# A change to a kernel

A Trainium2 kernel in raw Bass. Each change is traced through the code before it is run; then its result is given, and at the end why.

## The inputs

From the reference program:

~~~python
D_MODEL = 2048
BATCH = 1
SEQ = 256
DEPTH = 1
CHUNK = 64
D_MIX = D_MODEL
D_LRU = D_MIX // 2
N_LRU_HEADS = 8
LRU_HEAD_DIM = D_LRU // N_LRU_HEADS
D_SC = D_MIX - D_LRU
N_SC_GROUPS = 16
SC_GROUP_DIM = D_SC // N_SC_GROUPS
LRU_CONV_W = 4
SC_CONV_W = 3
RG_C = 8.0
D_FF = 5632
EPS = 1e-6
D_IN = 2 * D_LRU + 3 * D_SC
kernel_name = "hybrid_rglru_shortconv_macaron_block"
_drawn_inputs = setup_inputs
def setup_inputs(seed: int = 0) -> dict:
    key = jax.random.key(seed)
    ks = jax.random.split(key, 32)
    f32 = jnp.float32
    def nrm(k, shape, fan_in):
        return jax.random.normal(k, shape, f32) * (fan_in ** -0.5)
    def gain(k, shape):
        return 1.0 + 0.05 * jax.random.normal(k, shape, f32)
    L = DEPTH
    u = jax.random.uniform(ks[20], (L, D_LRU), f32, 0.9, 0.999)
    a0 = u ** (1.0 / RG_C)
    lam = jnp.log(a0) - jnp.log1p(-a0)
    return {
        "x": jax.random.normal(ks[0], (BATCH, SEQ, D_MODEL), f32),
        "ffn1_pre_g": gain(ks[1], (L, D_MODEL)),
        "ffn1_w_gate": nrm(ks[2], (L, D_MODEL, D_FF), D_MODEL),
        "ffn1_w_up": nrm(ks[3], (L, D_MODEL, D_FF), D_MODEL),
        "ffn1_w_down": nrm(ks[4], (L, D_FF, D_MODEL), D_FF),
        "ffn1_post_g": gain(ks[5], (L, D_MODEL)),
        "mix_pre_g": gain(ks[6], (L, D_MODEL)),
        "w_in": nrm(ks[7], (L, D_MODEL, D_IN), D_MODEL),
        "lru_conv_w": nrm(ks[8], (L, LRU_CONV_W, D_LRU), LRU_CONV_W),
        "lru_conv_b": 0.01 * jax.random.normal(ks[9], (L, D_LRU), f32),
        "lru_w_r": nrm(ks[10], (L, N_LRU_HEADS, LRU_HEAD_DIM, LRU_HEAD_DIM), LRU_HEAD_DIM),
        "lru_b_r": 0.01 * jax.random.normal(ks[11], (L, N_LRU_HEADS, LRU_HEAD_DIM), f32),
        "lru_w_i": nrm(ks[12], (L, N_LRU_HEADS, LRU_HEAD_DIM, LRU_HEAD_DIM), LRU_HEAD_DIM),
        "lru_b_i": 0.01 * jax.random.normal(ks[13], (L, N_LRU_HEADS, LRU_HEAD_DIM), f32),
        "lru_lambda": lam,
        "sc_conv_w": nrm(ks[14], (L, SC_CONV_W, D_SC), SC_CONV_W),
        "w_out": nrm(ks[15], (L, D_MIX, D_MODEL), D_MIX),
        "mix_post_g": gain(ks[16], (L, D_MODEL)),
        "ffn2_pre_g": gain(ks[17], (L, D_MODEL)),
        "ffn2_w_gate": nrm(ks[18], (L, D_MODEL, D_FF), D_MODEL),
        "ffn2_w_up": nrm(ks[19], (L, D_MODEL, D_FF), D_MODEL),
        "ffn2_w_down": nrm(ks[21], (L, D_FF, D_MODEL), D_FF),
        "ffn2_post_g": gain(ks[22], (L, D_MODEL)),
    }
def setup_inputs(seed=0):
    import zlib
    import numpy as np
    out = dict(_drawn_inputs(seed))
    spreads = {}
    factors = {'lru_conv_b': 3.309, 'lru_b_r': 64.0, 'lru_b_i': 52.549, 'ffn2_post_g': 3.577}
    for name, (base, spread) in spreads.items():
        noise = np.random.default_rng([zlib.crc32(name.encode()), seed]).standard_normal(out[name].shape)
        drawn = base * np.exp(spread * noise) if base else spread * noise
        out[name] = __import__('jax').numpy.asarray(drawn.astype(out[name].dtype))
    for name, factor in factors.items():
        out[name] = (out[name] * factor).astype(out[name].dtype)
    return out
~~~

## The kernel

This version passes the check below. Parts that the changes do not touch are left out, as marked.

~~~python
import concourse.bass as bass
from concourse import mybir
from contextlib import ExitStack
import math
P = 128
TOK = 2
W = 512
GK = 2
SLOTS = 4
EPS = 1e-6
def hybrid_block_kernel(nc, x, f1_pre, f1_wg, f1_wu, f1_wd, f1_post, mix_pre, w_in, conv_w, conv_b,
                        w_r, b_r, w_i, b_i, lam, sc_w, w_out, mix_post, f2_pre, f2_wg, f2_wu, f2_wd,
# ... lines 13 to 16 left out
    D, F = f1_wg.shape[1], f1_wg.shape[2]
    DIN = w_in.shape[2]
    DL = lam.shape[1]
    HEADS = w_r.shape[1]
    TAPS_A, TAPS_B = conv_w.shape[1], sc_w.shape[1]
    T = TOK * P
    KD, KF = D // P, F // P
    MC = W // P
# ... lines 25 to 27 left out
    GP, GF = KD // GK, KF // GK
# ... lines 29 to 37 left out
    before, uses, last_use, count = [], [], [None] * SLOTS, [0] * SLOTS
# ... lines 39 to 62 left out
    SEVEN = [(2, 4, 6)] + [(0, 2, 3, 4, 6)] * (HALVES - 1)
# ... lines 64 to 93 left out
    DS = tuple(g for g, k in enumerate(KK) if k % 2 == 0 and (SLOTS + 2 if g < GF else SLOTS) <= k < GF - 2)
    ND, NF_D = len(DS), (GF - 2 - SLOTS) // 2
# ... lines 96 to 108 left out
    with ctx:
# ... lines 110 to 117 left out
        xT_hi = sb("xT_hi", [P, KD, T], f32r)
        xT_lo = sb("xT_lo", [P, KD, T], f32r)
# ... lines 120 to 125 left out
        NB = 2 * KD + (TAPS_A + 4 + TAPS_B) * HEADS
        small_a = sb("small_a", [KD, P])
        small_b = sb("small_b", [NB, P])
        cst = sb("cst", [P, KD + NB])
# ... lines 130 to 135 left out
        soft = sb("soft", [P, 5, HEADS])
# ... lines 137 to 216 left out
        ps = ctx.enter_context(nc.psum_tensor("ps", [P, 8 * W], f32))
        XP, HD = 4, 6
        def bank(n, width=W, start=0):
            if isinstance(n, int):
                return ps[:, n * W + start:n * W + start + width]
            return ps[:, ds(n * W + start, width)]
        def columns(n, width=W):
            return slice(n * width, n * width + width) if isinstance(n, int) else ds(n * width, width)
        def part(t):
            return slice(t * P, t * P + P)
# ... lines 227 to 248 left out
        blk_lo = sem("blk_lo")
# ... lines 250 to 261 left out
        lam_neg = sem("lam_neg")
        lam_sig = sem("lam_sig")
# ... lines 264 to 360 left out
        BLOCKS = [(0, 0), (0, 1), (1, 0), (1, 1), (0, 2), (0, 3), (1, 2), (1, 3)]
        NBLK = len(BLOCKS)
        CONV_W, CONV_B, B_R, B_I, LAM, SC_W = (
            3 * KD + HEADS * n for n in (0, TAPS_A, TAPS_A + 1, TAPS_A + 2, TAPS_A + 3, TAPS_A + 4))
        HI_FIRST = ("split:0 hi:0 split:1 hi:1 split:2 split:3 hi:2 hi:3 split:4 hi:4 split:5 hi:5 "
                    "split:6 split:7 hi:6 hi:7")
        LO_FIRST = HI_FIRST.replace("hi", "lo")
        HI = ("square:0 split:0 hi:0 split:1 split:2 square:1 hi:1 split:3 hi:2 hi:3 split:4 hi:4 "
              "split:5 hi:5 split:6 split:7 hi:6 hi:7")
        LO = ("part:0 part:1 post:0 update:0 update:1 split:0 lo:0 split:1 post:1 split:2 update:2 lo:1 update:3 "
              "lo:2 update:4 lo:3 bank:0 update:5 split:4 lo:4 bank:1 update:6 lo:5 split:6 "
              "update:7 split:7 lo:6 lo:7")
        POOL_SPLITS = ((), (3, 5), (3, 5))
        def order(steps):
            return [(what, int(n)) for what, n in (step.split(":") for step in steps.split())]
        PHASE = ("up1", "in", "up2")
        Z = [(kind, jc) for kinds in (("gate", "lru"), ("c", "x", "b")) for jc in range(JC) for kind in kinds]
        Z_COL = {kind: n * DL for n, kind in enumerate(("lru", "gate", "b", "c", "x"))}
        NZ = len(Z)
        Z_SCALE = {(q + 1, 3 if q else 5): q for q in range(NZ)}
        Z_TAKE = {(q + 2, 0): q for q in range(NZ - 1)}
# ... lines 382 to 387 left out
        def _(sync):
# ... lines 389 to 393 left out
            def load_gain(g, first=0, end=D):
                sync.dma_start(gpost[:, first:end], g[:, first:end].broadcast_to([P, end - first])).then_inc(gpost_in, 16)
            def load_small_b():
                row = 0
                for a, n in ((mix_pre[0].rearrange("(k p) -> k p", p=P), KD), (f2_pre[0].rearrange("(k p) -> k p", p=P), KD)):
# ... lines 399 to 406 left out
            def load_chunk(pl, w, c, js):
                for j in js:
                    load(pl, j, w[:, GK * j:GK * j + GK, columns(c)])
            def ffn(f):
# ... lines 411 to 419 left out
                for j in range(GP):
                    load_chunk(Place(up + GP), w_up, 0, [j])
                    if f == 1 and j == 3:
                        sync.wait_ge(resid_new, 2 * NBLK)
# ... lines 424 to 429 left out
                for g in range(NU):
# ... lines 431 to 444 left out
                    else:
                        sync.dma_start(b.rearrange("p (k n) c -> p k (n c)", k=GK),
                                       w_down[:, k:k + GK, first:first + 2 * W]).then_inc(d_full[g % 4], 16)
# ... lines 448 to 461 left out
            def load_half(f, w, q):
                it, c = q
                for p in range(GP):
                    if c == 0 and p < 4:
# ... lines 466 to 468 left out
                        elif p == 0:
                            sync.wait_ge(blk_sq, NBLK * (2 * f + 1))
# ... lines 471 to 477 left out
                    if seven(q, p):
# ... lines 479 to 483 left out
                        sync.dma_start(raw_u[:, B12], w[:, GK * p + 1, cols(1, 1)]).then_inc(pair_raw[p], 16)
                    if q[1] or p >= 4:
                        sync.wait_ge(unit_used, unit_count(f, q, p - 4))
                    if seven(q, p):
                        sync.dma_start(raw_u[:, B21:B22 + 1].rearrange("p n c -> p (n c)"),
                                       w[:, GK * p, cols(0, 2)]).then_inc(unit_raw[p % 4], 16)
                        sync.dma_start(raw_u[:, B11], w[:, GK * p + 1, cols(0, 1)]).then_inc(unit_raw[p % 4], 16)
                    else:
                        sync.dma_start(raw_u.rearrange("p (k n) c -> p k (n c)", k=GK),
                                       w[:, GK * p:GK * p + GK, cols(0, 2)]).then_inc(unit_raw[p % 4], 16)
# ... lines 494 to 496 left out
            for q, (kind, jc) in enumerate(Z):
                for j in range(GP):
# ... lines 499 to 502 left out
                    elif (q, j) == (3, 0):
# ... lines 504 to 510 left out
            for n in range(TOK * NC):
                t, c = n // NC, n % NC
                sync.wait_ge(resid_new, 2 * NBLK + n + 1)
# ... lines 514 to 516 left out
        def _(pool):
# ... lines 518 to 523 left out
            def splits(r):
                pl = Place(starts[PHASE[r]])
                for j in POOL_SPLITS[r]:
                    pool.wait_ge(hi_ready, pl.count(j))
                    pool.wait_ge(lo_ready, pl.count(j - 1))
                    s = pl.slot(j)
                    pool.tensor_tensor(w_lo[:, s], raw[:, s], w_hi[:, s].bitcast(f32), ALU.subtract
                                       ).then_inc(lo_ready, 1)
            def pre(r):
                pool.wait_ge(mean_pre, r + 1)
                pool.tensor_tensor(rstd[:, 1, :], mean[:, 1, :], power[:], ALU.pow).then_inc(rstd_pre, 1)
            def forms(f):
                for k, (t, c) in enumerate(BLOCKS):
                    pool.wait_ge(blk_lo, NBLK * 2 * f + k + 1)
                    tiles = slice(MC * c, MC * c + MC)
                    pool.tensor_tensor(x32[:, tiles, part(t)], xT_hi[:, tiles, part(t)].bitcast(f32),
                                       xT_lo[:, tiles, part(t)].bitcast(f32), ALU.add).then_inc(x32_done, 1)
                pool.wait_ge(x32_done, NBLK * (f + 1))
                def form(name, p):
                    return xf32[:, FORM[p, name]:FORM_END:6, 1]
                def tile(p, k, t):
                    return x32[:, 2 * p + k:KD:4, part(t)]
                base = NF * f
                pool.tensor_tensor(form("D1", 0), tile(0, 1, 0), tile(0, 1, 1), ALU.subtract).then_inc(form_sum, 1)
                pool.tensor_tensor(xf32[:, FORM[0, "D2"], 1], x32[:, 0, part(0)], x32[:, 0, part(1)], ALU.subtract
                                   ).then_inc(form_sum, 1)
                pool.tensor_tensor(form("D1", 1), tile(1, 1, 0), tile(1, 1, 1), ALU.subtract).then_inc(form_sum, 1)
                pre(2 * f)
                pool.tensor_tensor(form("D2", 1), tile(1, 0, 0), tile(1, 0, 1), ALU.subtract).then_inc(form_sum, 1)
                pool.tensor_tensor(form("S1", 0), tile(0, 1, 1), tile(0, 0, 1), ALU.add).then_inc(form_sum, 1)
                pool.wait_ge(form_sum, base + 5)
                pool.tensor_tensor(form("S2", 0), form("S1", 0), tile(0, 1, 0), ALU.subtract).then_inc(form_sum, 1)
                pair_sum(f, 0, 2)
            def pair_sum(f, q, p):
                first = W + 2 * W * (q // 2)
                pool.wait_ge(pair_raw[p], pair_count(f, (0, q), p))
                pool.dma_start(unit(u_raw, p)[:, B12], ffn_w[f][q % 2][:, GK * p + 1, first:first + W],
# ... lines 561 to 568 left out
            def second_lo(f, q):
                b, lo, hi = unit(u_raw, 1), unit(u_lo, 1), unit(u_hi, 1)
                pool.wait_ge(unit_hi, unit_count(f, (0, q), 1))
                pool.wait_ge(t_lo_done, seven_count(f, (0, q), 0))
                pool.tensor_tensor(lo[:, 0:2], b[:, 0:2], hi[:, 0:2].bitcast(f32), ALU.subtract)
                pool.tensor_tensor(lo[:, 2:4], b[:, 2:4], hi[:, 2:4].bitcast(f32), ALU.subtract).then_inc(pool_lo, 1)
# ... lines 575 to 594 left out
        def _(act):
            sc = nc.scalar
            act.dma_start(small_a[:], f1_pre[0].rearrange("(k p) -> k p", p=P)).then_inc(small_a_in, 16)
            act.wait_ge(pool_set, 1)
            sc.activation(act_g[:, 0, 0:1], power[:, 0:1], ACT.Copy).then_inc(table_in, 1)
            act.wait_ge(table_in, 1)
            def split(pl, j):
# ... lines 602 to 605 left out
                sc.copy(w_hi[:, s], raw[:, s]).then_inc(hi_ready, 1)
# ... lines 607 to 614 left out
            def last_square(d, t):
                if t == 0:
                    act.wait_ge(tok0_done, (1, 1 + NC, 2 + NC)[d])
                else:
                    act.wait_ge(w_used, starts[("in", "up2", "end")[d]])
# ... lines 620 to 628 left out
            def block_hi(r, k):
                t, c = BLOCKS[k]
                act.wait_ge(blk_xp, NBLK * r + k + 1)
                for m in range(MC):
                    f = MC * c + m
                    ins = sc.activation(xT_hi[:, f, part(t)], bank(2 * c + t, P, m * P), ACT.Copy,
                                        scale=cst[:, r * KD + f:r * KD + f + 1])
                ins.then_inc(blk_hi, 1)
            def block_squares(r, j):
                for k in (2 * j, 2 * j + 1):
                    t, c = BLOCKS[k]
                    if r:
                        act.wait_ge(resid_new, NBLK * (r - 1) + k + 1)
                    if k or r:
                        act.wait_ge(blk_sq, NBLK * r + k)
                    sc.activation(act_g[:, t], resid[:, t, columns(c)], ACT.Square,
                                  accum_out=sums[:, 1, t, c:c + 1]).then_inc(blk_sq, 1)
            def hand_over(r):
                pl = Place(starts[PHASE[r]])
                act.wait_ge(cst_ready, min(r, 1) + 1)
                for what, n in order(HI_FIRST if r == 0 else HI):
                    if what == "split":
                        split(pl, n)
                    elif what == "hi":
# ... lines 653 to 655 left out
            def hidden_copy(f, r, src, first, t):
                act.wait_ge(hid_xp, r)
                tiles = slice(first, first + MC) if isinstance(first, int) else ds(first, MC)
                sc.copy(hT32[:, tiles, part(t)], bank(src).rearrange("p (m q) -> p m q", q=P)).then_inc(hT_out, 1)
            def pair_copy(f, q, n, src=XB):
# ... lines 661 to 664 left out
                first = MC * (1 + 2 * i + k)
                if not isinstance(it, int):
                    r, first = it * (TURN * TOK) + r, it * (TURN * MC) + first
                hidden_copy(f, r, src, first, t)
            def form_hi_of(f, *ns):
                for n in ns:
                    act.wait_ge(form_sum, NF * f + n + 1)
                    sc.copy(xf[:, FORMS[n], 0], xf32[:, FORMS[n], 1]).then_inc(form_hi, 1)
            FORMS_AT = {GP + 5: (0, 1), GP + 6: (2,), GP + 7: (3,)}
            def first_chunks(f):
                pl = Place(starts[f"up{f + 1}"])
                for j in range(GP, 2 * GP):
                    if j < GP + 4:
                        block_squares(2 * f, j - GP)
                    if f == 0 and j == GP + 6:
                        act.wait_ge(lam_neg, 1)
                        sc.activation(soft[:, 1], soft[:, 0], ACT.Sigmoid).then_inc(lam_sig, 1)
                    split(pl, j)
                    form_hi_of(f, *FORMS_AT.get(j, ()))
                act.wait_ge(w_used, pl.count(GP - 1))
                act.wait_ge(rstd_pre, 1 + 2 * f)
                for t in range(TOK):
                    sc.activation(act_g[:, t], bank(t), ACT.Silu, scale=rstd[:, 1, t:t + 1]).then_inc(silu_done, 1)
                half_hi(f, (0, 0), 0)
                form_hi_of(f, 4, 5, 6)
                half_hi(f, (0, 0), 1)
            def half_hi(f, q, p):
# ... lines 692 to 696 left out
                sc.copy(unit(u_hi, p), unit(u_raw, p)).then_inc(unit_hi, 1)
            def sums_hi(f, q, p):
# ... lines 699 to 702 left out
                sc.copy(t_hi[u][:], tsum[:, u]).then_inc(t_hi_done, 1)
            def m1_copy(f, q):
# ... lines 705 to 708 left out
                elif c % 2 == 0:
# ... lines 710 to 712 left out
                sc.copy(product(q, 0), bank(M1)).then_inc(m1_out, 1)
            def half_copy(f, q, n):
                if q[1] == 0 and n < TOK:
                    hidden_copy(f, ROUNDS * f + n + 1, XB, 0, n)
                elif q[1] and q[1] % 2 == 0:
# ... lines 718 to 754 left out
            def hidden_hi(f, b):
# ... lines 756 to 758 left out
                sc.copy(hT_hi[:, tiles], hT32[:, tiles]).then_inc(hT_hi_done, 1)
# ... lines 760 to 768 left out
            def ffn(f):
# ... lines 770 to 804 left out
                down_hi(f, GF)
                down_hi(f, GF + 1)
                for c in range(2):
                    for t in range(TOK):
                        act.wait_ge(rest_added, TOK * NC * f + TOK * c + t + 1)
                        bank_square(c, t, kept(c))
                down_hi(f, GF + 2)
                down_hi(f, GF + 3)
                for g in DS[ND - NF_D:]:
                    down_sums_hi(f, g)
                    if g < NU - 1:
                        down_hi(f, g + 1)
                        down_hi(f, g + 2)
                last = Place(down)
                for j in range(SLOTS):
                    split(last, j)
                first_sum_out(f, 1)
                for j in range(SLOTS, 2 * SLOTS):
                    split(last, j)
                act.wait_ge(rest_ready, 8 * (f + 1))
                for c in range(2):
                    act.wait_ge(fg_done, TOK * NC * 2 * f + TOK * (c + 1))
                    for t in range(TOK):
                        sc.copy(bank(2 * c + t), kept(c)[:, t]).then_inc(kept_out, 1)
# ... lines 829 to 832 left out
            def first_sum_out(f, pair):
# ... lines 834 to 837 left out
                sc.copy(rest_of[pair][:, 0, 0], d_bank(GF * pair, N1)).then_inc(n1_out, 1)
            def form_hi_of_down(f, n, late=False):
                act.wait_ge(d_form, 8 * f + 4 * late + n + 1)
                sc.copy(xg[:, D_FORMS[late], n, 0], xg32[:, D_FORMS[late], n, 1]).then_inc(d_form_hi, 1)
            def down_hi(f, p):
# ... lines 843 to 846 left out
                elif p in DS:
                    act.wait_ge(*d_pair_sum(f, p))
                sc.copy(d_hi[n][:], d_raw[n][:]).then_inc(d_hi_done, 1)
            def down_sums_hi(f, p):
# ... lines 851 to 853 left out
                sc.copy(dsum_hi[:], dsum[:]).then_inc(dsum_hi_done, 1)
# ... lines 855 to 863 left out
            def z_take(q):
# ... lines 865 to 868 left out
                for h in range(2):
                    src = bank(XP + h).rearrange("p (m q) -> p m q", q=T)
                    dst = slice(2 * h, 2 * h + 2)
                    if kind == "gate":
                        sc.activation(gl[jc][:, dst], src, ACT.Gelu_apprx_tanh).then_inc(z_taken, 1)
                    elif kind == "lru":
                        sc.copy(xpad[:, dst, pad:], src).then_inc(z_taken, 1)
                    else:
                        sc.copy(cc[:, dst], src).then_inc(z_taken, 1)
            def gates(jc, what, ms):
                for m in ms:
                    hd = jc * MC + m
                    if what == "sigmoid":
# ... lines 882 to 885 left out
                        sc.activation(ii[:, m], bank(HD + m % 2, T, T), ACT.Sigmoid,
                                      bias=cst[:, B_I + hd:B_I + hd + 1]).then_inc(head_sig, 1)
                    elif what == "exp":
                        act.wait_ge(head_sig, hd + 1)
                        sc.activation(aa[:, m], rr[:, m], ACT.Exp, scale=sp8n[:, hd:hd + 1]).then_inc(a_done, 1)
                    else:
                        act.wait_ge(a_done, hd + 1)
                        sc.activation(rr[:, m], rr[:, m], ACT.Tanh, scale=sp4[:, hd:hd + 1]).then_inc(tanh_done, 1)
                if what == "root":
                    act.wait_ge(tanh_done, MC * (jc + 1))
                    sc.activation(bb[:], rr[:], ACT.Sqrt).then_inc(sqrt_done, 1)
# ... lines 897 to 905 left out
            def mixer_steps(q, j):
# ... lines 907 to 914 left out
                if (q, j) in Y_PART:
                    n = Y_PART[q, j]
                    act.wait_ge(y_ready, n + 1)
                    sc.copy(hT_hi[:, MC * n:MC * n + MC, :], yy[:]).then_inc(y_hi, 1)
# ... lines 919 to 932 left out
        def _(dve):
            ve = nc.vector
            steps = [0]
            def chain(ins):
                steps[0] += 1
                ins.then_inc(step, 1)
                dve.wait_ge(step, steps[0])
            def split(pl, j):
                s = pl.slot(j)
                dve.wait_ge(hi_ready, pl.count(j))
                ve.tensor_tensor(w_lo[:, s], raw[:, s], w_hi[:, s].bitcast(f32), ALU.subtract
                                 ).then_inc(lo_ready, 1)
            def gain_bank(d, n, t):
# ... lines 946 to 948 left out
                ve.scalar_tensor_tensor(out=out, in0=bank(n * 2 + t), scalar=math.sqrt(D if d == 1 else D / 4),
                                        in1=gpost[:, columns(n)], op0=ALU.mult, op1=ALU.mult).then_inc(fg_done, 1)
# ... lines 951 to 957 left out
            def update(d, n, t, c):
# ... lines 959 to 964 left out
                ve.scalar_tensor_tensor(out=resid[:, t, columns(c)], in0=bank(2 * c + t),
                                        scalar=rstd[:, 0, t:t + 1], in1=resid[:, t, columns(c)],
                                        op0=ALU.mult, op1=ALU.add).then_inc(resid_new, 1)
            def block_lo(r, k):
                t, c = BLOCKS[k]
                dve.wait_ge(blk_hi, NBLK * r + k + 1)
                for m in range(MC):
                    f = MC * c + m
                    ins = ve.scalar_tensor_tensor(out=xT_lo[:, f, part(t)], in0=bank(2 * c + t, P, m * P),
                                                  scalar=cst[:, r * KD + f:r * KD + f + 1],
                                                  in1=xT_hi[:, f, part(t)].bitcast(f32),
                                                  op0=ALU.mult, op1=ALU.subtract)
                ins.then_inc(blk_lo, 1)
            def hand_over(r):
                pl = Place(starts[PHASE[r]])
                for what, n in order((LO_FIRST, LO, LO)[r]):
                    if what == "split":
                        if n - 1 in POOL_SPLITS[r]:
                            dve.wait_ge(lo_ready, pl.count(n - 1))
                        split(pl, n)
                    elif what == "lo":
                        block_lo(r, n)
                    elif what == "post":
                        post_norm(r - 1, n)
                    elif what == "part":
                        part_sum(r - 1, n)
                    elif what == "bank":
                        gain_bank(r - 1, NC - 1, n)
                    else:
                        update(r - 1, n, *BLOCKS[n])
            def pre_norm(r):
                dve.wait_ge(blk_sq, NBLK * (r + 1))
                ve.reduce_sum(tot[:, 1, :], sums[:, 1, :, 0:NC], axis=AX.X).then_inc(tot_pre, 1)
                dve.wait_ge(tot_pre, r + 1)
                ve.tensor_scalar(mean[:, 1, :], tot[:, 1, :], 1 / D, EPS, ALU.mult, ALU.add).then_inc(mean_pre, 1)
            def hidden(f):
                dve.wait_ge(w_used, starts[f"up{f + 1}"] + 2 * GP)
                dve.wait_ge(silu_done, TOK * (f + 1))
                for t in range(TOK):
                    ve.scalar_tensor_tensor(out=hid[:, t], in0=bank(2 + t), scalar=rstd[:, 1, t:t + 1],
                                            in1=act_g[:, t], op0=ALU.mult, op1=ALU.mult).then_inc(hid_done, 1)
            def pair_hidden(f, q, t):
                dve.wait_ge(act_ready, lin(q, 1, TOK * PAIRS * f + t))
                dve.wait_ge(evac, lin(q, EVAC, EVAC * (HALVES * f + 1)))
                ve.scalar_tensor_tensor(out=half(q)[t][:], in0=half(q)[t][:], scalar=rstd[:, 1, t:t + 1],
                                        in1=half((0, 0))[t][:], op0=ALU.mult, op1=ALU.mult).then_inc(pair_hid, 1)
            def hidden_lo(f, b):
# ... lines 1012 to 1014 left out
                tiles = slice(MC * b, MC * b + MC)
                ve.tensor_tensor(hT_lo[:, tiles], hT32[:, tiles], hT_hi[:, tiles].bitcast(f32), ALU.subtract
                                 ).then_inc(hT_lo_done, 1)
            def fourth_sum(f):
                dve.wait_ge(form_sum, NF * f + 6)
                ve.tensor_tensor(xf32[:, FORM[0, "S4"]:FORM_END:6, 1], x32[:, 0:KD:4, part(0)],
                                 xf32[:, FORM[0, "S2"]:FORM_END:6, 1], ALU.subtract).then_inc(form_sum, 1)
            def sums_of_unit_3(f):
# ... lines 1023 to 1025 left out
                ve.tensor_tensor(one("S1"), x32[:, 7, part(1)], x32[:, 6, part(1)], ALU.add).then_inc(form_sum, 1)
                dve.wait_ge(form_sum, NF * f + 8)
                ve.tensor_tensor(one("S2"), one("S1"), x32[:, 7, part(0)], ALU.subtract).then_inc(form_sum, 1)
                dve.wait_ge(form_sum, NF * f + 9)
                ve.tensor_tensor(one("S4"), x32[:, 6, part(0)], one("S2"), ALU.subtract).then_inc(form_sum, 1)
            def form_lo_of(f, *ns):
                for n in ns:
# ... lines 1033 to 1035 left out
                    ve.tensor_tensor(xf[:, FORMS[n], 1], xf32[:, FORMS[n], 1], xf[:, FORMS[n], 0].bitcast(f32),
                                     ALU.subtract).then_inc(form_lo, 1)
            FORMS_AT = {GP + 5: (0, 1), GP + 6: (2,), GP + 7: (3,)}
            def first_chunks(f):
                pl = Place(starts[f"up{f + 1}"])
                for j in range(GP, 2 * GP):
                    if j == GP + 4:
                        pre_norm(2 * f)
                    if f == 0 and j in (GP + 5, GP + 7):
                        softplus(("lambda", "series")[j == GP + 7])
                    split(pl, j)
                    form_lo_of(f, *FORMS_AT.get(j, ()))
            def half_lo(f, q, p):
                dve.wait_ge(unit_hi, unit_count(f, q, p))
                if seven(q, p):
                    dve.wait_ge(sums_done, sums_count(f, q, p))
                ve.tensor_tensor(unit(u_lo, p), unit(u_raw, p), unit(u_hi, p).bitcast(f32), ALU.subtract
                                 ).then_inc(unit_lo, 1)
            def half_sums(f, q, p):
# ... lines 1055 to 1059 left out
                elif seven_place(q, p) == 1:
                    dve.wait_ge(form_sum, NF * (f + 1))
                b, u = unit(u_raw, p), tsum[:, n]
                ve.tensor_tensor(u[:, U2], b[:, B12], b[:, B22], ALU.subtract).then_inc(sums_done, 1)
                dve.wait_ge(sums_done, sums_count(f, q, p, 1))
                ve.tensor_tensor(u[:, V4:V3 + 1], b[:, B21:B11 + 1:2], u[:, U2:U2 + 1].broadcast_to([P, 2, W]),
                                 ALU.subtract).then_inc(sums_done, 1)
            def sums_lo(f, q, p):
                u = seven_sem(q, p)
                dve.wait_ge(t_hi_done, seven_count(f, q, p))
                ve.tensor_tensor(t_lo[:, u], tsum[:, u], t_hi[u][:].bitcast(f32), ALU.subtract).then_inc(t_lo_done, 1)
            def bank_sums(f, q, js):
                e = [product(q, b) for b in range(4)]
                base, banks = EVAC * HALVES * f, 5 * HALVES * f
                for j in js:
                    if j == 0:
                        dve.wait_ge(m1_out, lin(q, 1, HALVES * f + 1))
                        dve.wait_ge(bank_done, lin(q, 5, banks + 2))
                        ins = ve.tensor_tensor(e[1], bank(M6), e[0], ALU.add)
                    elif j == 1:
                        dve.wait_ge(evac, lin(q, EVAC, base + 1))
                        dve.wait_ge(unit_used, unit_count(f, q, LAST_SEVEN))
                        ins = ve.tensor_tensor(e[2], e[1], bank(M7), ALU.subtract)
                    elif j == 2:
                        dve.wait_ge(bank_done, lin(q, 5, banks + 4))
                        ins = ve.tensor_tensor(e[0], bank(M2), e[0], ALU.add)
                    elif j == 3:
                        dve.wait_ge(evac, lin(q, EVAC, base + 2))
                        ins = ve.tensor_tensor(e[1], bank(M3), e[1], ALU.subtract)
                    elif j == 4:
                        dve.wait_ge(bank_done, lin(q, 5, banks + 5))
                        ins = ve.tensor_tensor(e[3], bank(M5), e[2], ALU.subtract)
                    elif j == 5:
                        dve.wait_ge(evac, lin(q, EVAC, base + 4))
                        ins = ve.tensor_tensor(e[1], bank(M5), e[1], ALU.add)
                    else:
                        dve.wait_ge(evac, lin(q, EVAC, base + 5))
                        dve.wait_ge(unit_used, unit_count(f, q, GP - 1))
                        ins = ve.tensor_tensor(e[2], bank(M4), e[2], ALU.add)
                    ins.then_inc(evac, 1)
# ... lines 1100 to 1138 left out
            def summed_chunks(d, g0, n_groups, hook):
                with dve.Fori(0, NC - 1) as it:
                    for j in range(n_groups):
# ... lines 1142 to 1144 left out
                        split(Place(g0 + n_groups, it, n_groups), j)
            def ffn(f):
                up, down = starts[f"up{f + 1}"], starts[f"down{f + 1}"]
                hand_over(2 * f)
                first_chunks(f)
                fourth_sum(f)
                half_lo(f, (0, 0), 0)
                form_lo_of(f, 4, 5, 6)
                half_steps(f, (0, 0))
                if f == 0:
                    softplus("end")
                for c in range(1, HALVES):
                    half_steps(f, (0, c))
                last = (0, HALVES - 1)
                hidden_lo(f, 0)
                down_lo(f, 0)
                bank_sums(f, last, range(2))
                hidden_lo(f, 1)
                down_lo(f, 1)
# ... lines 1164 to 1178 left out
                for g in DS[:ND - NF_D]:
# ... lines 1180 to 1184 left out
                    for n in range(4):
                        if g == DS[1]:
                            down_form(f, n, True)
                        elif g == DS[3]:
# ... lines 1189 to 1194 left out
                    for t in range(TOK):
                        add_rest(f, t, c)
                down_lo(f, GF + 1)
                for c in range(2):
                    for t in range(TOK):
                        gain_bank(2 * f, c, t)
                down_lo(f, GF + 2)
                for g in DS[ND - NF_D:]:
                    down_sums(f, g)
                    down_lo(f, g)
                    down_sums_lo(f, g)
                    if g < NU - 1:
                        down_lo(f, g + 1)
                last = Place(down)
                for j in range(SLOTS):
                    split(last, j)
                down_rest(f, 1)
                for t in range(TOK):
                    add_rest(f, t, NC - 1)
                for j in range(SLOTS, 2 * SLOTS):
                    split(last, j)
                for t in range(TOK):
                    add_rest(f, t, 2)
                for t in range(TOK):
                    gain_bank(2 * f, 2, t)
            def down_form(f, n, late=False):
                units = D_FORMS[late]
                def tile(k, t):
                    first = GK * (SLOTS + 2 * units.start) + k
                    return hT32[:, first:first + 2 * GK * (units.stop - units.start - 1) + 1:2 * GK, part(t)]
# ... lines 1225 to 1231 left out
                elif n != D1:
                    dve.wait_ge(d_form, 8 * f + 4 * late + n)
                if n == S1:
                    ins = ve.tensor_tensor(form(S1), tile(1, 1), tile(0, 1), ALU.add)
                elif n == S2:
                    ins = ve.tensor_tensor(form(S2), form(S1), tile(1, 0), ALU.subtract)
                elif n == S4:
                    ins = ve.tensor_tensor(form(S4), tile(0, 0), form(S2), ALU.subtract)
                else:
                    ins = ve.tensor_tensor(form(D1), tile(1, 0), tile(1, 1), ALU.subtract)
                ins.then_inc(d_form, 1)
            def down_form_lo(f, n, late=False):
                u = D_FORMS[late]
                dve.wait_ge(d_form_hi, 8 * f + 4 * late + n + 1)
                ve.tensor_tensor(xg[:, u, n, 1], xg32[:, u, n, 1], xg[:, u, n, 0].bitcast(f32), ALU.subtract
                                 ).then_inc(d_form_lo, 1)
            def down_lo(f, p):
# ... lines 1249 to 1252 left out
                ve.tensor_tensor(d_lo[n][:], d_raw[n][:], d_hi[n][:].bitcast(f32), ALU.subtract).then_inc(d_lo_done, 1)
            def down_sums(f, p):
# ... lines 1255 to 1266 left out
                ve.tensor_tensor(dsum[:, U2], b[:, B12], b[:, B22], ALU.subtract).then_inc(d_sums, 1)
                dve.wait_ge(d_sums, 2 * ds_count(f, p) - 1)
                ve.tensor_tensor(dsum[:, V4:V3 + 1], b[:, B21:B11 + 1:2], dsum[:, U2:U2 + 1].broadcast_to([P, 2, W]),
                                 ALU.subtract).then_inc(d_sums, 1)
            def down_sums_lo(f, p):
                dve.wait_ge(dsum_hi_done, ds_count(f, p))
                ve.tensor_tensor(dsum_lo[:], dsum[:], dsum_hi[:].bitcast(f32), ALU.subtract).then_inc(dsum_lo_done, 1)
            def down_rest(f, pair):
# ... lines 1275 to 1283 left out
                ve.tensor_tensor(n21, n12, total(N7), ALU.subtract).then_inc(rest_ready, 1)
                ve.tensor_tensor(n12, total(N5), n12, ALU.subtract).then_inc(rest_ready, 1)
                dve.wait_ge(rest_ready, done + 2)
                ve.tensor_tensor(n22, total(N5), n21, ALU.subtract).then_inc(rest_ready, 1)
            def add_rest(f, t, c):
# ... lines 1289 to 1295 left out
                elif c == 2:
                    dve.wait_ge(w_used, pl.count(SLOTS - 1))
                else:
                    dve.wait_ge(d_used, d_count(f, DS[-1]))
                ve.tensor_tensor(bank(2 * c + t), bank(2 * c + t), rest_of[c // 2][:, t, c % 2], ALU.add
                                 ).then_inc(rest_added, 1)
            def softplus(what):
                s, q, neg, w, w2 = (soft[:, n] for n in range(5))
                if what == "lambda":
                    dve.wait_ge(small_xp, 2)
                    ve.tensor_copy(cst[:, KD:], bank(7, NB)).then_inc(cst_ready, 1)
                    dve.wait_ge(cst_ready, 2)
                    lam_t = cst[:, LAM:LAM + HEADS]
                    chain(ve.tensor_scalar(neg, lam_t, -1.0, None, ALU.mult))
                    ve.tensor_tensor(s, lam_t, neg, ALU.min).then_inc(lam_neg, 1)
                elif what == "series":
                    dve.wait_ge(lam_sig, 1)
                    chain(ve.tensor_scalar(w, q, -1.0, 2.0, ALU.mult, ALU.add))
                    chain(ve.reciprocal(w, w))
                    chain(ve.tensor_tensor(w, w, q, ALU.mult))
                    chain(ve.tensor_tensor(w2, w, w, ALU.mult))
                    chain(ve.tensor_scalar(s, w2, 1 / 17, None, ALU.mult))
                    for k in range(7, 0, -1):
                        chain(ve.scalar_tensor_tensor(out=s, in0=s, scalar=1 / (2 * k + 1), in1=w2,
                                                      op0=ALU.add, op1=ALU.mult))
                else:
                    chain(ve.scalar_tensor_tensor(out=s, in0=s, scalar=1.0, in1=w, op0=ALU.add, op1=ALU.mult))
                    chain(ve.tensor_scalar(neg, neg, 0.0, 4.0, ALU.max, ALU.mult))
                    chain(ve.scalar_tensor_tensor(out=sp4[:], in0=s, scalar=8.0, in1=neg,
                                                  op0=ALU.mult, op1=ALU.add))
                    chain(ve.tensor_scalar(sp8n[:], sp4[:], -2.0, None, ALU.mult))
            def conv(dst, m, first_col, taps, weights, bias, done=None):
                for k in range(taps):
                    src = xpad[:, m, first_col + k:first_col + k + T]
                    wk = cst[:, weights + HEADS * k:weights + HEADS * k + 1]
                    if k == 0 and bias is not None:
                        ins = ve.tensor_scalar(dst[:, m], src, wk, bias, ALU.mult, ALU.add)
                    elif k == 0:
                        ins = ve.tensor_scalar(dst[:, m], src, wk, None, ALU.mult)
                    else:
                        ins = ve.scalar_tensor_tensor(out=dst[:, m], in0=src, scalar=wk, in1=dst[:, m],
                                                      op0=ALU.mult, op1=ALU.add)
                    if k == taps - 1 and done is not None:
                        ins.then_inc(done, 1)
                    else:
                        chain(ins)
            def lru_conv(jc, m):
                hd = jc * MC + m
                dve.wait_ge(z_taken, 2 * Z.index(("lru", jc)) + 2)
                if jc:
                    dve.wait_ge(head_mm, MC * jc)
                conv(xc, m, 0, TAPS_A, CONV_W + hd, cst[:, CONV_B + hd:CONV_B + hd + 1], xc_ready)
            def lru(jc, what):
                if what == "ix":
                    dve.wait_ge(head_sig, jc * MC + MC)
# ... lines 1351 to 1360 left out
                else:
                    if jc:
                        dve.wait_ge(y_lo, jc)
                    ve.tensor_tensor(yy[:], yc[:], gl[jc][:], ALU.mult).then_inc(y_ready, 1)
            def z_take(q):
# ... lines 1366 to 1373 left out
                for h in range(2):
                    src = bank(XP + h).rearrange("p (m q) -> p m q", q=T)
                    dst = slice(2 * h, 2 * h + 2)
                    if kind == "x":
                        ve.tensor_tensor(xpad[:, dst, pad:], src, cc[:, dst], ALU.mult).then_inc(z_taken, 1)
                    else:
                        ve.tensor_tensor(yy[:, dst], src, yc[:, dst], ALU.mult).then_inc(z_taken, 1)
# ... lines 1381 to 1395 left out
            def mixer_steps(q, j):
# ... lines 1397 to 1406 left out
                if (q, j) in Y_PART:
                    n = Y_PART[q, j]
                    dve.wait_ge(y_hi, n + 1)
                    ve.tensor_tensor(hT_lo[:, MC * n:MC * n + MC, :], yy[:],
                                     hT_hi[:, MC * n:MC * n + MC, :].bitcast(f32), ALU.subtract).then_inc(y_lo, 1)
            ve.memset(hT_lo[:, 0:GK, :].bitcast(f32), 0.0).then_inc(idle_set, 1)
            dve.wait_ge(small_xp, 1)
            ve.tensor_copy(cst[:, 0:KD], bank(6, KD)).then_inc(cst_ready, 1)
# ... lines 1415 to 1434 left out
        def _(pe):
# ... lines 1436 to 1445 left out
            def group(pl, j, hi, lo, jk, n_groups, banks):
                pe.wait_ge(lo_ready, pl.count(j))
                for t in range(TOK):
                    last = products(pl, j, hi, lo, GK * jk, t, banks[t], jk == 0, jk == n_groups - 1)
                last.then_inc(w_used, 1)
            def last_groups(pl, j0, hi, lo, n_groups, banks, at_group=None, r=None):
                for t in range(TOK):
                    for j in range(j0, n_groups):
# ... lines 1454 to 1459 left out
                        last = products(pl, j, hi, lo, GK * j, t, banks[t], j == 0, j == n_groups - 1)
# ... lines 1461 to 1464 left out
            def idle_products(n, tiles=GK):
                for _ in range(n):
                    te.matmul(bank(7, tiles * T), hT_lo[:, 0, part(0)],
                              hT_lo[:, 0:tiles, :].rearrange("p k n -> p (k n)"), start=True, stop=True)
            def block_transpose(r, k):
                t, c = BLOCKS[k]
                if r:
                    pe.wait_ge(resid_new, NBLK * (r - 1) + k + 1)
                else:
                    pe.wait_ge(x_in[k], 16)
                for m in range(MC):
                    last = te.transpose(bank(2 * c + t, P, m * P), resid[:, t, c * W + m * P:c * W + m * P + P],
                                        ident[:])
                last.then_inc(blk_xp, 1)
            def first_chunk(r):
                pl = Place(starts[PHASE[r]])
                def mm(k, h):
                    t, c = BLOCKS[k]
                    j = 2 * c + h
                    pe.wait_ge(lo_ready, pl.count(j))
                    pe.wait_ge(blk_lo, NBLK * r + k + 1)
                    last = products(pl, j, xT_hi, xT_lo, GK * j, t, bank(t), j == 0, j == GP - 1)
                    if t == TOK - 1:
                        last.then_inc(w_used, 1)
                if not r:
                    idle_products(6)
                    block_transpose(r, 0)
                block_transpose(r, 1)
# ... lines 1493 to 1500 left out
                for k in range(2, NBLK):
                    mm(k, 0)
                    if k + 2 < NBLK:
# ... lines 1504 to 1514 left out
            def hidden_transpose(f, t):
# ... lines 1516 to 1518 left out
                for m in range(MC):
# ... lines 1520 to 1533 left out
            def half_unit(f, q, p):
# ... lines 1535 to 1550 left out
                if not seven(q, p):
                    end = p == GP - 1
# ... lines 1553 to 1564 left out
                first, end = p == SEVEN[c][0], p == SEVEN[c][-1]
# ... lines 1566 to 1644 left out
            def down_unit(f, g):
# ... lines 1646 to 1664 left out
                first, end = g in (DS[0], GF + 3), g in (DS[ND - NF_D - 1], DS[-1])
# ... lines 1666 to 1736 left out
            te.transpose(bank(6, KD), small_a[:], ident[0:KD, 0:KD]).then_inc(small_xp, 1)
# ... lines 1738 to 1784 left out
~~~

## The check

Each version is built for the chip and then run in the instruction-level simulator with its race detector on. The run must end, and the outputs must be finite and agree with the reference within bounds. A version can fail by a data race, a semaphore race, a deadlock, NaN or inf, wrong values, a read of memory that it has not written, or a refusal by the build. The simulator fills memory that was never written with NaN and refuses most reads of bytes that still belong to an earlier tile. The race detector takes semaphore waits and drains, with what follows from them, as order. Queue order serves between TensorE's matmuls and transposes, except in the row-tile case below; on another engine it does not order a compute instruction's write after an earlier compute instruction's read, whatever the distance. It also counts as data races, when nothing orders them, two engines on one PSUM bank and 32-partition quadrant, reads included; two matmuls from different row tiles of one tiling mode into one bank and quadrant; and two Pool instructions in which different Q7 cores both read or both write the same 16 partitions, the cores being counted from each operand's start partition. A wait on an engine's compute instruction covers its earlier compute instructions. Most reads of SBUF or PSUM bytes last written under another tensor's name are refused, padding included.

## Change 1, to the kernel above

~~~diff
--- before.py
+++ after.py
@@ -367,10 +367,10 @@
         LO_FIRST = HI_FIRST.replace("hi", "lo")
         HI = ("square:0 split:0 hi:0 split:1 split:2 square:1 hi:1 split:3 hi:2 hi:3 split:4 hi:4 "
               "split:5 hi:5 split:6 split:7 hi:6 hi:7")
-        LO = ("part:0 part:1 post:0 update:0 update:1 split:0 lo:0 split:1 post:1 split:2 update:2 lo:1 update:3 "
-              "lo:2 update:4 lo:3 bank:0 update:5 split:4 lo:4 bank:1 update:6 lo:5 split:6 "
+        LO = ("part:0 part:1 post:0 update:0 update:1 split:0 lo:0 split:1 post:1 update:2 lo:1 update:3 "
+              "split:3 lo:2 update:4 lo:3 bank:0 update:5 split:4 lo:4 bank:1 update:6 lo:5 split:6 "
               "update:7 split:7 lo:6 lo:7")
-        POOL_SPLITS = ((), (3, 5), (3, 5))
+        POOL_SPLITS = ((), (2, 5), (2, 5))
         def order(steps):
             return [(what, int(n)) for what, n in (step.split(":") for step in steps.split())]
         PHASE = ("up1", "in", "up2")
@@ -534,7 +534,7 @@
                 pool.tensor_tensor(rstd[:, 1, :], mean[:, 1, :], power[:], ALU.pow).then_inc(rstd_pre, 1)
             def forms(f):
                 for k, (t, c) in enumerate(BLOCKS):
-                    pool.wait_ge(blk_lo, NBLK * 2 * f + k + 1)
+                    pool.wait_ge(blk_lo, MC * (NBLK * 2 * f + k + 1))
                     tiles = slice(MC * c, MC * c + MC)
                     pool.tensor_tensor(x32[:, tiles, part(t)], xT_hi[:, tiles, part(t)].bitcast(f32),
                                        xT_lo[:, tiles, part(t)].bitcast(f32), ALU.add).then_inc(x32_done, 1)
@@ -970,11 +970,10 @@
                 dve.wait_ge(blk_hi, NBLK * r + k + 1)
                 for m in range(MC):
                     f = MC * c + m
-                    ins = ve.scalar_tensor_tensor(out=xT_lo[:, f, part(t)], in0=bank(2 * c + t, P, m * P),
-                                                  scalar=cst[:, r * KD + f:r * KD + f + 1],
-                                                  in1=xT_hi[:, f, part(t)].bitcast(f32),
-                                                  op0=ALU.mult, op1=ALU.subtract)
-                ins.then_inc(blk_lo, 1)
+                    ve.scalar_tensor_tensor(out=xT_lo[:, f, part(t)], in0=bank(2 * c + t, P, m * P),
+                                            scalar=cst[:, r * KD + f:r * KD + f + 1],
+                                            in1=xT_hi[:, f, part(t)].bitcast(f32),
+                                            op0=ALU.mult, op1=ALU.subtract).then_inc(blk_lo, 1)
             def hand_over(r):
                 pl = Place(starts[PHASE[r]])
                 for what, n in order((LO_FIRST, LO, LO)[r]):
@@ -1482,7 +1481,7 @@
                     t, c = BLOCKS[k]
                     j = 2 * c + h
                     pe.wait_ge(lo_ready, pl.count(j))
-                    pe.wait_ge(blk_lo, NBLK * r + k + 1)
+                    pe.wait_ge(blk_lo, MC * (NBLK * r + k) + GK * (h + 1))
                     last = products(pl, j, xT_hi, xT_lo, GK * j, t, bank(t), j == 0, j == GP - 1)
                     if t == TOK - 1:
                         last.then_inc(w_used, 1)
~~~

### Trace

1. The hunks, in order.
- Hunk 1: `LO` loses `split:2` and gains `split:3` before `lo:2`; `POOL_SPLITS` goes from (3, 5) to (2, 5) for r = 1, 2. Touches `lo_ready`, `hi_ready`, `w_lo`, `raw`, `w_hi`.
- Hunk 2: the Pool wait in `forms` becomes `blk_lo >= MC * (NBLK * 2 * f + k + 1)`. Touches `xT_lo`, `xT_hi`, `x32`.
- Hunk 3: `block_lo` increments `blk_lo` on each of its MC instructions instead of on the last. Touches `xT_lo`, bank `2 * c + t`.
- Hunk 4: the TensorE wait in `mm` becomes `blk_lo >= MC * (NBLK * r + k) + GK * (h + 1)`. Touches `xT_hi`, `xT_lo`, `bank(t)`.
Constants: MC = 4, GK = 2, NBLK = 8, KD = 16, GP = 8, SLOTS = 4.

2. Hunk 1, `lo_ready` with two producers, r = 1. Write c(j) for `pl.count(j)`, taken as rising by one per group. Question: can two increments meet one wait? VectorE `split:0` and `split:1` raise it to c(1). The Pool split 2 waits `hi_ready >= c(2)` and `lo_ready >= pl.count(j - 1)` = c(1), then gives c(2). VectorE `split:3` finds `n - 1 in POOL_SPLITS[r]` true and waits for c(2) first. `split:4` follows on the same queue, Pool split 5 waits c(4), `split:6` waits c(5), `split:7` ends. All eight splits occur once and the chain stays single file.

3. Deadlock around the moved split. VectorE order: `update:2 lo:1 update:3 split:3 lo:2`. `split:3` needs ScalarE `split:3`, which in `HI` follows `square:1 hi:1`. `square:1` waits `resid_new` for blocks 2 and 3, so it needs `update:3`, which stands before `split:3`. `hi:1` needs `block_transpose(r, 1)`, which needs `update:1`. Pool split 2 needs ScalarE `split:2` and VectorE `split:1`, both earlier. The waits at the head of the ScalarE `split` (602 to 605) are left out. No cycle shows in the printed lines.

4. Hunks 2 and 3, the new count. Block k of round r now lifts `blk_lo` from 4(8r + k) to 4(8r + k) + 4. In `forms(0)`, k = 0 waits 4 and k = 7 waits 32; in `forms(1)`, k = 0 waits 68 = 4(16 + 0) + 4 and k = 7 waits 96. Each is the full block, as before. VectorE is the only producer, so every value has one meaning. Other waits on `blk_lo`, if any, are left out.

5. Hunk 4, operand reads. `mm(k, h)` has `j = 2 * c + h` and starts at tile `GK * j` = 4c + 2h, so it reads tiles 4c + 2h and 4c + 2h + 1; `block_lo` writes tile `f = MC * c + m`. With r = 0, k = 2 (t = 1, c = 0), h = 0: tiles 0, 1, wait 8 + 2 = 10, reached after m = 0, 1. With h = 1: tiles 2, 3, wait 12. With k = 7, h = 1: wait 32. The reads of `xT_lo` are covered. `xT_hi` is covered too, because `block_lo` begins with `dve.wait_ge(blk_hi, NBLK * r + k + 1)` and `blk_hi` rises on the last of the four copies.

6. Hunk 4, the PSUM side. Question: does the earlier release let TensorE write a bank that VectorE still reads? `products(..., t, bank(t), ...)` writes bank t; `block_lo` reads `bank(2 * c + t, P, m * P)` over all 128 partitions. The two banks coincide when c = 0, that is for k = 0 (t = 0, bank 0) and k = 2 (t = 1, bank 1). For k = 1, 3, 4, 5, 6, 7 VectorE reads banks 2, 3, 4, 6, 5, 7, which differ from the accumulators.

7. k = 2 by hand, from the printed loop `for k in range(2, NBLK): mm(k, 0)`. r = 0: `mm(2, 0)` has t = 1, j = 0. It waits `lo_ready >= c(0)`, given by `split:0` long before, and `blk_lo >= 10`. It then issues matmuls into bank 1. VectorE at that point has finished m = 0, 1 of `block_lo(0, 2)` and has m = 2, 3 left, which read bank 1 at columns 256 to 383 and 384 to 511. Under the old wait, `NBLK * r + k + 1` = 3, the increment sat on m = 3 and ordered all four reads before the write. That order is gone.

8. Can another wait close it? An earlier TensorE wait would have to cover `lo:2` completely. In `LO_FIRST` the order is `split:2 split:3 lo:2 lo:3 split:4`, so only `lo_ready >= c(4)` or `blk_lo >= 12` would do. The first mm calls with j = 4 come at k = 4, and `blk_lo >= 12` is first asked for by `mm(2, 1)`, after `mm(2, 0)`. Lines 1493 to 1500 are left out; they precede the loop that starts at k = 2. `block_transpose` waits only on `x_in` at r = 0. No printed wait orders the two.

9. What the overlap means. `bank(t)` has the default width W = 512, so the output spans the columns that m = 2, 3 still have to read: a write after read on the same bytes, holding the transposed block. It is also a bank conflict. The Trainium skill, "PSUM — Partial Sum Buffer", states that two engines on one bank and quadrant collide even at different columns, and that guarding goes by bank and quadrant, not by address. The check counts both as a data race, whatever the timing.

10. k = 0. The same arithmetic holds for the call that handles block 0 with h = 0: wait 2, bank 0 written while m = 2, 3 of `lo:0` read bank 0. That call is left out, so the finding rests on k = 2. Rounds 1 and 2 repeat it: `mm(2, 0)` waits 42 where the block ends at 44, and 74 where it ends at 76.

11. Remaining places. A later `block_transpose` into another bank writes banks 4 to 7 in the loop, apart from the bank that `lo:k` reads; its place in the loop (1504 to 1514) is left out. No buffer is added, the Pool split keeps SBUF operands only, and the largest count, 96, matches 4 × 8 × 3.

12. Weighing. The split reordering and the Pool wait close in steps 2 to 4. The unordered pair of steps 7 to 9 lies in round 0, ahead of anything hunk 1 touches, and is unordered on every schedule. Wrong values could follow from the overwrite, but the detector meets the pair first. The forecast is a data race on the PSUM accumulator bank between the TensorE write of `mm(k, 0)` and the last reads of `block_lo`.

Verdict before the run: it fails with a data race (chance of passing: 4 in 100).

### Result

The version failed with a data race.

~~~text
PsumBankConflict: PSUM bank conflict (core 0): PE WRITE(ps) and the earlier DVE READ(ps) both use PSUM bank 0, partitions 0-31, and nothing orders them: the earlier instruction is DVE instruction #7 and engine PE is only synchronized with DVE instructions through #5.
Prior Instruction I-4467 : DVE TensorScalarPtr out=[dt.float32r@xT_lo_set+768:[[4096, 128], [1, 128]]] in=[dt.float32@ps_set+384:[[4096, 128], [1, 128]], dt.float32@cst_set+3:[[136, 128], [1, 1]], dt.float32@xT_hi_set+768:[[4096, 128], [1, 128]]] op0=AluOpType.mult reverse0=False op1=AluOpType.subtract reverse1=False apply_transpose=False is_tensor_scalar_addr=False is_scalar_tensor_tensor=True is_tensor_tensor_scan=False negate_second_output=False  update:S[blk_lo]++1
Current Instruction I-7671 :  PE Matmult wait:S[blk_lo]>=2 out=[dt.float32@ps_set:[[4096, 128], [1, 512]]] in=[dt.float32r@w_hi_set:[[4096, 128], [1, 512]], dt.float32r@xT_hi_set:[[4096, 128], [1, 128]]] start_tensor_calc=True stop_tensor_calc=False tile_size=(128, 128) tile_position=(0, 0) 
~~~

## Trying a fix

Step 10 found this for block 0, with step 7's mechanism: `blk_lo>=2` is `mm(0, 0)`; DVE #7, at `ps_set+384`, is `m` = 3, while TensorE knows only through #5. Where `c == 0`, the wait must cover all `MC` reads before `bank(t)` is written.

~~~diff
--- before.py
+++ after.py
@@ -1482,5 +1482,5 @@
                     j = 2 * c + h
                     pe.wait_ge(lo_ready, pl.count(j))
-                    pe.wait_ge(blk_lo, MC * (NBLK * r + k) + GK * (h + 1))
+                    pe.wait_ge(blk_lo, MC * (NBLK * r + k) + (GK * (h + 1) if c else MC))
                     last = products(pl, j, xT_hi, xT_lo, GK * j, t, bank(t), j == 0, j == GP - 1)
                     if t == TOK - 1:
~~~

Blocks 0 and 2 now wait for the full `MC` reads of banks 0 and 1 in every round; other blocks keep the half-block release, since VectorE reads banks 2 to 7 there. The stronger wait matches the old order, so no new deadlock should follow. The remaining risk is a left-out wait on `blk_lo` still counting blocks, or a fault in the moved splits that the first one hid. Chance of passing: 86 in 100.

The patched version passed the check.

The pass confirms the cure, on the simulator and not on a chip: at c = 0 the wait covers all four reads of a block before `bank(t)` is written, in every round. It gives up the half-block start of `mm(0, 0)` and `mm(2, 0)`; for c = 1 to 3 it stays. The check shows that the kernel passes with the moved splits and the new `forms` count together; no run tested either alone. No other place to mend shows in the printed lines.

## Why change 1 failed

The rule is the one in the check: two engines on one PSUM bank and 32-partition quadrant need an order, whichever columns they touch. Before the change the increment on the last instruction of `block_lo` gave it, since a wait on an engine's compute instruction covers its earlier compute instructions.

On a chip, accesses that overlap in time raise `PSUM_COLLISION` and mostly spoil the reads, and the matmul overwrites transposed data not yet read.

The trace in hindsight. Step 3 is false in one claim: it has `square:1` wait on `resid_new` for blocks 2 and 3 and so need `update:3`. `hi:1` follows `square:1` in `HI`, and `lo:1`, which waits for `hi:1`, precedes `update:3` in both the old and the new `LO`, so that reading would deadlock the kernel, which passes. The branch that handles `square` (653 to 655) is left out. The error does not touch the fault.

Step 6 decided it, by finding the two blocks whose bank is also the accumulator. The run reported the first of them, which step 10 derived but set aside because its call is left out; the pair that steps 7 to 9 work through, for k = 2, was not named, and the patched version closes it with a wait of 12 in round 0.

Steps 2, 3, 5, 8 and 11 rested partly on left-out lines (`Place.count`, the ScalarE `split` waits, `products`, the `mm` order, the transposes). The patched version keeps the reordered splits and the Pool wait of steps 2 to 4, and it passes, which bears out that they bring neither a race nor a deadlock here.

To carry over. When a wait is relaxed from a whole block to part of it, check what the producer's remaining instructions still read or write against what the consumer touches, its outputs included, as well as whether the data that the consumer needs is ready. Here that means comparing the matmul's output PSUM bank with the bank those instructions read, for every block index.
